# A change to a kernel

A Trainium2 kernel in raw Bass. Each change is traced through the code before it is run; then its result is given, and at the end why.

## The inputs

From the reference program:

~~~python
D_MODEL = 1024
BATCH = 1
SEQ = 1024
DEPTH = 1
GRID_W = 64
N_MIXERS = 3
HEAD_DIM = 64
D_FF = 4 * D_MODEL
D_PLE = 256
NA_HEADS = D_MODEL // HEAD_DIM
NA_KH_MAX = 8
NA_KW = 16
GQA_HEADS = D_MODEL // HEAD_DIM
GQA_KV_HEADS = GQA_HEADS // 4
GQA_GROUP = GQA_HEADS // GQA_KV_HEADS
Q_BLOCK = 128
ROPE_THETA = 10000.0
ML_HEADS = 8
ML_DV = D_MODEL // ML_HEADS
ML_DQK = ML_DV // 2
ML_CHUNK = 64
N_A = (DEPTH + N_MIXERS - 1) // N_MIXERS
N_B = (DEPTH + N_MIXERS - 2) // N_MIXERS
N_C = DEPTH // N_MIXERS
DN_ALPHA = (2 * DEPTH) ** 0.25
DN_BETA = (8 * DEPTH) ** -0.25
EPS = 1e-6
kernel_name = 'hybrid_natten_gqa_mlstm_encoder'
~~~

The reference program's inputs, by name, type and shape:

~~~text
x: float32 [1, 1024, 1024]
p: float32 [1, 1, 1024, 256]
na_w_qkv: float32 [1, 1024, 3072]
na_rpb: float32 [1, 16, 15, 31]
na_w_o: float32 [1, 1024, 1024]
gq_w_qkv: float32 [0, 1024, 1536]
gq_q_norm: float32 [0, 64]
gq_k_norm: float32 [0, 64]
gq_w_o: float32 [0, 1024, 1024]
ml_w_in: float32 [0, 1024, 3104]
ml_b_gates: float32 [0, 32]
ml_norm_g: float32 [0, 1024]
ml_w_o: float32 [0, 1024, 1024]
ln1_g: float32 [1, 1024]
ln1_b: float32 [1, 1024]
w_ff1: float32 [1, 1024, 4096]
w_ff2: float32 [1, 4096, 1024]
ln2_g: float32 [1, 1024]
ln2_b: float32 [1, 1024]
w_ple_gate: float32 [1, 1024, 1024]
w_ple_proj: float32 [1, 256, 1024]
~~~

## The kernel

This version passes the check below. Parts that the changes do not touch are left out, as marked.

~~~python
from contextlib import ExitStack
import numpy as np
import concourse.bass as bass
from concourse import mybir
P = 128
D = 1024
T = 1024
HEAD = 64
HEADS = D // HEAD
PAIRS = HEADS // 2
GRID_W = 64
ROWS = T // GRID_W
# ... lines 13 to 15 left out
KC = D // P
HALF = 512
# ... lines 18 to 29 left out
K_, Q_ = range(2)
# ... lines 31 to 36 left out
GROUP_MMS = KC * len(PASSES)
PAIR_GROUPS = 4
FILL = PAIR_GROUPS * GROUP_MMS
# ... lines 40 to 47 left out
QUARTER = GROUPS // 2
AHEAD_GROUPS = ((K_, 0, 2), (K_, 1, 3), (Q_, 0, 0))
AHEAD_PRODUCTS = GROUP_MMS * len(AHEAD_GROUPS)
KC2 = KC // 2
W_HIGHS, W_LOWS = 2, 4
# ... lines 53 to 81 left out
    at = [(g // UNITS - 1, g % UNITS + UNITS), (g // UNITS, g % UNITS)]
# ... lines 83 to 96 left out
    at = [((jn, gi, h), UNITS * (jn - 1) + GROUP_MMS // STEP_FILL * (gi + 1) + LAG + h)
          for jn in range(PAIRS) for gi in range(PAIR_GROUPS) for h in range(2)]
# ... lines 99 to 109 left out
def build_program(nc, x, p, w_qkv, rpb, w_o, ln1_g, ln1_b, w_ff1, w_ff2, ln2_g, ln2_b, w_gate, w_proj, mask, out):
    with ExitStack() as ctx:
        S = Shared()
        S.raw_at = aligned(nc.sbuf_base)
        S.raw = ctx.enter_context(nc.sbuf_tensor("weight_raw", [P, 4, D], F32))
        S.ident = ctx.enter_context(nc.sbuf_tensor("identity", [P, P], F32))
        S.act_at = aligned(nc.sbuf_base)
        S.act = [ctx.enter_context(nc.sbuf_tensor(f"act_T_{n}", [P, KC, T], F32R)) for n in ("hi", "lo")]
        S.free_at = aligned(nc.sbuf_base)
        KB = 1024
        S.x1_tile = nc.alloc_sbuf_tensor_at("x1_tile", [P, 2, D], F32, offset=S.free_at + 96 * KB)
        S.gate_w = [[nc.alloc_sbuf_tensor_at(f"gate_w_{n}{i}", [P, D], F32R, offset=S.free_at + place * KB)
                     for i, place in enumerate(places)]
                    for n, places in (("hi", (80, 88, 64, 68)), ("lo", (84, 92, 76, 72)))]
        S.ps = [ctx.enter_context(nc.psum_tensor(f"bank{i}", [P, HALF], F32)) for i in range(8)]
        S.oT = nc.dram_tensor("attention_T", [PAIRS, P, T], F32).ap()
        S.v_parts = nc.dram_tensor("v_parts", [PAIRS, P, GROUPS, 2, 2, HEAD], F32)
        S.rpb_rows = nc.dram_tensor("rpb_rows", [GC, HEADS, DR, 3 * GC], F32).ap()
        S.k_first = nc.dram_tensor("first_k", [2, P, T], F32)
        S.q_first = nc.dram_tensor("first_q", [2, P, HALF], F32)
        S.rpb_stored = ctx.enter_context(nc.semaphore("rpb_rows_stored_and_mask_in"))
        S.raw_in, S.wo_in, S.ff_in = ([ctx.enter_context(nc.semaphore(f"{n}_raw_in{i}")) for i in range(4)]
                                      for n in ("qkv", "w_o", "mlp"))
        S.x1 = nc.dram_tensor("x_after_attention", [GROUPS, P, D], F32).ap()
        S.x1T = nc.dram_tensor("x1_transposed", [2, 2, P, KC // 2, HALF], F32).ap()
        S.gated = nc.dram_tensor("gate", [GROUPS, P, D], F32).ap()
        S.embedded = nc.dram_tensor("ple_embedding", [GROUPS, P, D], F32).ap()
        S.y0 = nc.dram_tensor("residual_and_ple", [GROUPS, P, D], F32).ap()
        S.hid = nc.dram_tensor("hidden_combinations", [len(PRODUCTS), UNITS1, P, HALF], F32).ap()
        S.out_stored = ctx.enter_context(nc.semaphore("out_stored"))
        S.embed_stored = [ctx.enter_context(nc.semaphore(f"embed_stored{i}")) for i in range(3)]
        S.wo_hi, S.wo_lo = (ctx.enter_context(nc.semaphore(f"{m}_then_w_o_{n}_done"))
                            for m, n in (("v_operand_sums", "hi"), ("v_block_summed", "lo")))
        S.x1_stored = [ctx.enter_context(nc.semaphore(f"x1_stored{i}")) for i in range(2)]
        S.x11 = nc.alloc_sbuf_tensor_at("x1_T_B11", [P, KC // 2, HALF], F32, offset=S.free_at + 56 * KB)[:, :, :]
        S.whole = [nc.alloc_sbuf_tensor_at(f"x1_T_whole{q}", [P, KC // 2, P], F32, offset=at)[:, :, :]
                   for q, at in enumerate((S.free_at + 120 * KB, S.free_at + 124 * KB - 128))]
        S.x1T_stored = ctx.enter_context(nc.semaphore("x1_T_stored"))
        S.y_full, S.y_free, S.x1_ready, S.x1_turned, S.x1_copied, S.x1_lo, S.gate_hi, S.gate_lo = (
            ctx.enter_context(nc.semaphore(n)) for n in ("y_full", "y_free", "x1_ready", "x1_turned", "x1_T_copied",
                                                         "x1_T_lo_done", "gate_w_hi_done", "gate_w_lo_done"))
        S.block = ctx.enter_context(nc.Block())
        with ExitStack() as first:
            S.w_at = aligned(nc.sbuf_base)
            S.w = [first.enter_context(nc.sbuf_tensor(f"w_qkv_{n}", [P, 2, KC, P], F32R)) for n in ("hi", "lo")]
            S.w_hi, S.w_lo = (first.enter_context(nc.semaphore(f"w_{n}_done")) for n in ("hi", "lo"))
            attention(nc, S, x, w_qkv, rpb, mask, w_o, p, w_proj, ln1_g, ln1_b, w_gate)
        mlp(nc, S, w_ff1, w_ff2, ln2_g, ln2_b, w_gate, out)
def qkv_chunk(w_qkv, kind, offset):
    return bass.AP(w_qkv.tensor, w_qkv.offset + W_COLUMN[kind] + offset, [[3 * D, P], [P * 3 * D, KC], [1, P]])
def token_tile(a, g):
    width = a.shape[-1]
# ... lines 162 to 168 stand in the diff
LN_STEPS = 6
BLOCK_CHUNKS = 4
def load_rows(sp, S, slot, a, row, rows=1, cols=D, column=0):
    width = a.shape[-1]
    src = bass.AP(a.tensor, a.offset + row * width + column, [[width, P], [P * width, rows], [1, cols]])
    return sp.dma_start(S.raw[:, slot, :].rearrange("p (k n) -> p k n", k=rows), src)
def load_gate(sp, S, w_gate, i):
    load_rows(sp, S, 2 + i % 2, w_gate, 2 * i * P, 2, HALF, 0).then_inc(S.ff_in[2 + i % 2], 16)
def gate_high(nc, act, S, i):
    act.wait_ge(S.ff_in[2 + i % 2], 16 * (1 + i // 2))
    nc.scalar.activation(S.gate_w[0][i][:, :], S.raw[:, 2 + i % 2, :], ACT.Copy).then_inc(S.gate_hi, 1)
def gate_low(nc, eng, engine_of, S, i):
    eng.wait_ge(S.gate_hi, i + 1)
    engine_of.tensor_tensor(S.gate_w[1][i][:, :], S.raw[:, 2 + i % 2, :], S.gate_w[0][i][:, :].bitcast(F32),
                            ALU.subtract).then_inc(S.gate_lo, 1)
# ... lines 184 to 202 left out
def x1_high(nc, act, S, t):
    for q in range(2):
        turned = x1_T_tile(S, t, q)[:, :].rearrange("p (i t) -> p i t", i=4)
        act.wait_ge(S.x1_turned, 2 * t + (q + 1))
        if x1_has_parts(t, q):
            nc.scalar.activation(S.act[0][:, 4 * q:4 * q + 4, t * P:(t + 1) * P], turned, ACT.Copy).then_inc(S.x1_copied, 1)
        if t:
            act.wait_ge(S.x1T_stored, 32 * t)
        nc.scalar.activation(S.whole[q], turned, ACT.Copy).then_inc(S.x1_copied, 1)
def x1_low(nc, dve, S, t):
    for q in range(2):
        if x1_has_parts(t, q):
            dve.wait_ge(S.x1_copied, x1_copies(t, q))
            nc.vector.tensor_tensor(S.act[1][:, 4 * q:4 * q + 4, t * P:(t + 1) * P],
                                    x1_T_tile(S, t, q)[:, :].rearrange("p (i t) -> p i t", i=4),
                                    S.act[0][:, 4 * q:4 * q + 4, t * P:(t + 1) * P].bitcast(F32),
                                    ALU.subtract).then_inc(S.x1_lo, 1)
# ... lines 220 to 236 left out
def layer_norm_finish(nc, dve, row, mv, gain, shift, chain, at, deviation, count, ready):
# ... lines 238 to 243 left out
    for h in range(2):
        cols = slice(h * HALF, (h + 1) * HALF)
        part = row[:, cols].rearrange("p (k t) -> p k t", t=P)
        nc.vector.scalar_tensor_tensor(out=part, in0=part, scalar=mv[:, 4:5], in1=shift[:, h * KC // 2:(h + 1) * KC // 2, :],
                                       op0=ALU.mult, op1=ALU.add).then_inc(ready, 1)
def attention(nc, S, x, w_qkv, rpb, mask, w_o, p, w_proj, ln_g, ln_b, w_gate):
    with ExitStack() as ctx:
        def sb(name, shape, dt=F32):
            return ctx.enter_context(nc.sbuf_tensor(name, shape, dt))
        def sem(name):
            return ctx.enter_context(nc.semaphore(name))
# ... lines 255 to 278 left out
        prob_at = aligned(nc.sbuf_base)
# ... lines 280 to 288 left out
        w_added = sem("w_v_added")
# ... lines 290 to 296 left out
        v_full = sem("v_full")
# ... lines 298 to 305 left out
        out_stored, embed_stored = S.out_stored, S.embed_stored
        v_stored = ple_in = [sem(f"v_stored_then_ple_raw_in{i}") for i in range(V_COUNTS)]
        proj_w_hi = v_copied = sem("v_product_copied_then_w_proj_hi_done")
        proj_w_lo = s1_sum = sem("w_v_sum_1_then_w_proj_lo_done")
        p_turned = sem("p_turned")
        p_hi = x_raw = sem("x_raw_copied_then_p_hi_done")
        p_lo = t1_sum = sem("x_sum_1_then_p_lo_done")
        embed_full = sem("embed_full")
        embed_out = sem("embed_out")
        v_in = early_in = [sem(f"v_in_then_attention_early_in{t}") for t in range(2)]
        second_in = ln_in = sem("second_x_chunk_in_then_ln1_in")
        o_in = [sem(f"attention_tile_in{i}") for i in range(2)]
        tile_x_in = [sem(f"x_tile_in{i}") for i in range(2)]
        wo_hi, wo_lo = S.wo_hi, S.wo_lo
        v_operand_sum, v_sum = wo_hi, wo_lo
# ... lines 321 to 328 left out
        chunk_in = [sem(f"chunk_in{k}") for k in range(4)]
        x_first_in, w_first_in = S.raw_in[3], S.raw_in[2]
        first_hi, first_lo = sem("first_w_v_hi_done"), sem("first_w_v_lo_done")
# ... lines 332 to 338 left out
        def at(name, shape, offset, dt=F32):
            return nc.alloc_sbuf_tensor_at(name, shape, dt, offset=offset)
        BLOCK = 4 * KC2 * HALF
# ... lines 342 to 353 left out
        w11, w12, w_sum3, w_sum1 = (raw_and_low(f"w_v{n}", [P, KC2, HALF], place) for n, place in
                                    (("11", S.raw_at), ("12", S.raw_at + BLOCK), ("_sum3", S.w_at + BLOCK),
                                     ("_sum1", pair_places[2] + BLOCK)))
        w_sum2, w_sum4, w22 = w11, w12, w_sum1
        w11_lo = at("w_v11_low", [P, KC2, HALF], pair_places[1], F32R)
        w_kq = [raw_and_low(f"first_w_{n}", [P, KC, P], place) for n, place in (("k", S.w_at + BLOCK), ("q", prob_at))]
        w_kq_hi = [at(f"first_w_{n}_hi", [P, KC, P], place + BLOCK // 2, F32R)
                   for n, place in (("k", S.w_at + BLOCK), ("q", prob_at))]
        v_first = [at(f"v_product1_{i}", [P, HALF], place)[:, :] for i, place in
                   enumerate([inner_at + 4 * HALF * i for i in range(QUARTER - 1)] + [score_at])]
        v_five = at("v_product5", [P, QUARTER, HALF], prob_at + BLOCK)
        v_one_six = at("v_products1_6", [P, QUARTER, HALF], prob_at)
# ... lines 366 to 369 left out
                  7: lambda part, k: (x_sum_hi[0], x_sum3[1])[part][:, k, :],
                  4: lambda part, k: x_sum42[1][:, k, 0:HALF] if part else x_sum_hi[1][:, k, :]}
# ... lines 372 to 382 stand in the diff
            return V_PARTS.index((kind - 2, i)) + 1
        def x_sum_parts(p, k):
            return KC2 * V_SUMS.index(p) + k + 1
# ... lines 386 to 421 left out
        def low_count(kind, jn, pieces=W_LOWS):
            return W_LOWS * (2 * jn + kind - 1) + pieces
        def high_count(kind, jn, pieces=W_HIGHS):
# ... lines 425 to 431 stand in the diff
        def v_second_bank(i):
            return S.ps[(i + 1) % QUARTER][:, :]
# ... lines 434 to 437 left out
        def v_there(n):
            i = n % QUARTER
            return ((v_full, v_done(2, i)), (v_sum, QUARTER + i + 1), (v_sum, 2 * QUARTER + i + 1),
                    (v_full, v_done(4, i)))[n // QUARTER]
# ... lines 442 to 459 left out
            return 2 * k + t + 1
        def w_block(row, c):
# ... lines 462 to 467 stand in the diff
            return proj_ps[u % 2]
        def embed_place(u):
# ... lines 470 to 481 left out
        def _(sp):
            def load_w(kind, offset):
                sp.dma_start(S.raw[:, kind + 1, :].rearrange("p (k n) -> p k n", k=KC),
                             qkv_chunk(w_qkv, kind, offset)).then_inc(S.raw_in[kind], 16)
            def load_bias(h, jn):
                for qr in range(ROWS):
                    r0 = min(max(qr - KH // 2, 0), ROWS - KH)
                    start = (2 * jn + h) * DR * 3 * GC + (r0 - qr + KH - 1) * 3 * GC
                    if qr == 0:
                        sp.wait_ge(bias_ready, 2 * jn + h + 1 if jn else 2)
# ... lines 492 to 494 left out
            def k_twice(par, jn):
                for h in range(2):
                    own, other = slice(HEAD * h, HEAD * (h + 1)), slice(HEAD * (1 - h), HEAD * (2 - h))
                    for part in range(2):
                        if h == 0 and part == 0:
                            sp.wait_ge(proj_free, 2 * PAIR_GROUPS * jn + (4 + 4))
# ... lines 501 to 520 left out
            def load_v(par, jn):
                row = GROUPS * 2 * 2 * HEAD
                sp.dma_start(v_cat[:, par, :, :, :, :].bitcast(F32).rearrange("p g h a d -> p (g h a d)"),
                             bass.AP(S.v_parts, jn * P * row, [[row, P], [1, row]])).then_inc(v_in[par], 16)
            for k in range(KC):
# ... lines 526 to 528 left out
                if k == 1:
                    sp.wait_ge(chunk_in[0], 16)
                if k == 0:
                    sp.dma_start(*x_chunk(k, 0)).then_inc(chunk_in[k], 16)
                    sp.dma_start(*x_chunk(k, 1)).then_inc(x_first_in, 16)
                else:
                    sp.dma_start(*x_chunk(k, None)).then_inc(second_in if k == 1 else chunk_in[k % 4], 16)
                load_w_v(k).then_inc(chunk_in[k % 4] if k else w_first_in, 16)
                if k == 1:
                    load_first_w(K_, 0, KC2).then_inc(S.raw_in[0], 16)
                if k == KC2:
                    load_first_w(K_, KC2, KC2).then_inc(S.raw_in[1], 16)
                if k == KC2 + 1:
                    load_w_block(w_sum1[0], 0, 1).then_inc(s1_sum, 16)
            sp.wait_ge(S.raw_in[1], 16)
            sp.wait_ge(x_turned, x_turns(KC2, 1))
            load_first_w(Q_, 0, KC).then_inc(S.raw_in[1], 16)
# ... lines 546 to 550 left out
            sp.wait_ge(v_full, v_done(2, QUARTER - 1))
            load_w_block(w_sum4[0], 1, 0).then_inc(w_first_in, 16)
            sp.wait_ge(proj_full, 2)
            sp.wait_ge(chunk_in[0], 48)
            load_w_block(w_sum3[0], 0, 0).then_inc(chunk_in[0], 16)
            def store_first(e):
                kind, t, _ = AHEAD_GROUPS[e]
                sp.wait_ge(proj_free, 4 + 2 * (e + 1))
                place, width = (S.q_first, HALF) if kind == Q_ else (S.k_first, T)
                sp.dma_start(bass.AP(place, t * HALF, [[width, P], [P * width, 2], [1, HALF]]),
# ... lines 561 to 566 stand in the diff
                    for rows in (slice(0, HEAD), slice(HEAD, P)):
                        sp.dma_start(k_st[part][rows, 0, :, :].bitcast(F32),
                                     bass.AP(S.k_first, part * P * T, [[T, HEAD], [HEAD * T, 2], [1, T]]))\
# ... lines 570 to 574 left out
                                     bass.AP(S.q_first, (part * P + h * HEAD) * HALF, [[HALF, HEAD], [1, HALF]]))\
                          .then_inc(k_doubled, 16)
            for e in range(len(AHEAD_GROUPS)):
# ... lines 578 to 584 stand in the diff
            sp.wait_ge(S.rpb_stored, 16 * (GC + 1))
            sp.sem_inc(bias_ready, 2)
            for h in range(2):
                load_bias(h, 0)
            load_first()
# ... lines 590 to 601 stand in the diff
            load_v(0, 0)
            for n in range(3 * QUARTER, V_TILES):
                store_v(n)
            for h in range(2):
                load_bias(h, 1)
            def next_w(kind, jn):
                sp.wait_ge(w_hi, high_count(kind, jn - 1))
                sp.wait_ge(w_lo, low_count(kind, jn - 1))
                load_w(kind, jn * P)
            def load_p(th):
                for i in range(4):
                    sp.dma_start(S.raw[:, 2 + th, i * PLE:(i + 1) * PLE], token_tile(p, 4 * th + i)).then_inc(ple_in[2 + th], 16)
# ... lines 614 to 616 left out
            for j in range(LAST):
                if j + 2 < PAIRS:
                    next_w(K_, j + 2)
                if j == LAST - 1:
                    load_p(1)
                    for k in range(PC):
                        if k:
                            sp.wait_ge(w_lo, low_count(K_, LAST))
# ... lines 625 to 635 left out
                if j == LAST - 1:
                    sp.wait_ge(w_lo, low_count(Q_, LAST))
# ... lines 638 to 643 left out
            for n in range(PC):
                sp.wait_ge(proj_w_lo, W_SUMS_1 + n + 1)
# ... lines 646 to 722 left out
        def _(pool):
            nc.gpsimd.memset(S.ident[:, :], 0.0).then_inc(ident_step, 1)
            pool.wait_ge(ident_step, 1)
            nc.gpsimd.affine_select(out=S.ident[:, :], in_=S.ident[:, :], compare_op=ALU.not_equal, fill=1.0,
                                    base=0, pattern=[[-1, P]], channel_multiplier=1).then_inc(ident_step, 1)
            nc.gpsimd.memset(bias_in[:, :, :, :], MASKED).then_inc(ident_step, 1)
# ... lines 729 to 737 stand in the diff
                nc.gpsimd.tensor_tensor(prob[:, u % 4, 0:n], prob[:, u % 4, 0:n],
                                        recip[:, u % 4:u % 4 + 1].to_broadcast([P, n]), ALU.mult).then_inc(prob_ready, 1)
            def bias_parts(h):
# ... lines 741 to 743 left out
            def mask_bias(h, loads):
                pool.wait_ge(bias_loaded[h], loads)
                src, table, inner, _ = bias_parts(h)
                nc.gpsimd.tensor_tensor(inner, src, table, ALU.add)
# ... lines 748 to 750 left out
            def difference(out, a, b, count):
                nc.gpsimd.tensor_tensor(out, a, b, ALU.subtract).then_inc(count, 1)
            def add_w_block(place, row, c, nth):
                if nth:
                    pool.wait_ge(w_added, 16 * nth)
                nc.gpsimd.dma_start(place[:, :, :], w_block(row, c), accum_op=ALU.add).then_inc(w_added, 16)
            def x_sums_second_fourth(k):
# ... lines 758 to 780 stand in the diff
                mask_bias(h, 16 * ROWS)
                copy_bias(h)
            for i in range(W_LOWS):
                split(Q_, 0, i)
# ... lines 785 to 802 left out
            for g in range(STEPS):
# ... lines 804 to 809 left out
                for h in range(2):
                    jn = j + 1 - h
                    if not 0 < jn < PAIRS:
                        continue
                    if s == MASK_STEP[h]:
                        pool.wait_ge(score_done, UNITS * (jn - 1) + (GROUPS * (h + 1) + 2))
# ... lines 816 to 821 left out
            def tile(t, par, nth):
                if t >= 2:
                    pool.wait_ge(o_hi, t + 1)
                    nc.gpsimd.tensor_tensor(o_part[1][:, par, :, :], o_raw[:, par, :, :],
                                            o_part[0][:, par, :, :].bitcast(F32), ALU.subtract).then_inc(o_lo, 1)
                if t - 2 in GATE_SPLIT_TILE:
                    gate_low(nc, pool, nc.gpsimd, S, GATE_SPLIT_TILE.index(t - 2))
# ... lines 829 to 831 left out
        def _(act):
            def split(kind, jn, i):
                part = slice(i * KC // W_HIGHS, (i + 1) * KC // W_HIGHS)
# ... lines 835 to 843 stand in the diff
                act.wait_ge(proj_full, PAIR_GROUPS * jn + (gi + 1))
                nc.scalar.activation(dst[rows, par, h, t * HALF:(t + 1) * HALF], proj_ps[gi % 2][rows, :],
                                     ACT.Copy, scale=Q_SCALE if kind == Q_ else 1.0).then_inc(proj_hi, 1)
            def w_v_high(p, k):
                if p in (1, 2):
# ... lines 849 to 855 stand in the diff
                    .then_inc(first_hi, 1)
            def x_sum_high(p, k):
                if p == 5:
# ... lines 859 to 870 stand in the diff
                act.wait_ge(x_turned, x_turns(k, t))
                if k == 0 and t:
                    act.wait_ge(first_step, 2)
                src = x_chunk_T(k, t)
                nc.scalar.activation(x_raw_dest(k, t), src if k >= KC2 else src[:, :, QUARTER:GROUPS, :], ACT.Copy)\
                    .then_inc(x_raw, 1)
            def first_w_high(kind, i):
                part = slice(i * KC2, (i + 1) * KC2)
                act.wait_ge(*(S.raw_in[1], 32) if kind == Q_ else (S.raw_in[i], 16))
                nc.scalar.activation(w_kq_hi[kind][:, part, :], w_kq[kind][0][:, part, :], ACT.Copy).then_inc(first_hi, 1)
            def first_evac(e):
                kind, _, bank = AHEAD_GROUPS[e]
                act.wait_ge(proj_full, e + 1)
                nc.scalar.activation(kq_place[e][:, 0, :], S.ps[bank][:, :], ACT.Copy,
                                     scale=Q_SCALE if kind == Q_ else 1.0).then_inc(proj_hi, 2)
            def v_copy(p, i):
                if p == 6:
                    act.wait_ge(v_sum, i + 1)
                else:
                    act.wait_ge(v_full, v_done(p, i))
                out, bank = {1: (v_first[i], v_first_bank), 5: (v_five[:, i, :], v_second_bank),
                             6: (v_one_six[:, i, :], v_first_bank)}[p]
                nc.scalar.activation(out, bank(i), ACT.Copy).then_inc(v_copied, 1)
            def v_high(n):
# ... lines 895 to 897 left out
                nc.scalar.activation(v_place_of(n)[:, :, 0, :], v_source(n), ACT.Copy).then_inc(v_hi, 1)
            def x_high(k, t):
                act.wait_ge(x_turned, 2 * k + t + 1)
                nc.scalar.activation(x_dest(0, k, t), x_chunk_T(k, t), ACT.Copy).then_inc(x_hi, 1)
# ... lines 902 to 918 left out
            def out_low(j, h, b):
                act.wait_ge(pv_done, UNITS * j + (GROUPS * h + (5 if b == 0 else 8) + 3))
                act.wait_ge(out_done, 4 * j + (2 * h + b + 1))
                nc.scalar.activation(o_low[0:HEAD, b, :], out_ps[b][HEAD:P, :], ACT.Copy).then_inc(low_done, 1)
            def proj_work(s):
                if s in PROJ_STEP:
# ... lines 925 to 927 left out
                    nc.scalar.activation(S.act[0][:, 2 * k:2 * k + 2, 0:HALF],
                                         S.raw[:, k, :].rearrange("p (h n) -> p h n", h=2), ACT.Copy).then_inc(proj_w_hi, 1)
                for n in p_turns_at(s):
                    act.wait_ge(p_turned, n + 1)
                    nc.scalar.activation(pT_place(0, n), p_bank(n)[:, :], ACT.Copy).then_inc(p_hi, 1)
            def embedded(u):
# ... lines 934 to 938 left out
                nc.scalar.activation(embed_place(u), embed_bank(u)[:, :], ACT.Copy).then_inc(embed_out, 1)
# ... lines 940 to 955 left out
            for k in range(1, KC):
# ... lines 957 to 965 left out
                if k == 1:
                    first_w_high(K_, 0)
                if k == KC2:
                    first_w_high(K_, 1)
                if k < KC - 1:
                    w_v_high(1 + (k + 1) // KC2, (k + 1) % KC2)
# ... lines 972 to 974 left out
                if k > KC2:
                    x_sum_high(5, k - KC2 - 1)
# ... lines 977 to 992 stand in the diff
            for k in range(KC2):
                w_v_high(7, k)
                x_sum_high(7, k)
            for i in range(QUARTER):
                v_copy(6, i)
            for k in range(KC2):
                w_v_high(3, k)
            for k in range(KC2):
                x_sum_high(4, k)
            for k in range(KC2):
                w_v_high(4, k)
# ... lines 1004 to 1033 left out
            def split(t, par, nth):
                act.wait_ge(o_in[par], 16 * (nth + 1))
                act.wait_ge(y_full, 2 * t + 2)
                nc.scalar.activation(o_part[0][:, par, :, :], o_raw[:, par, :, :], ACT.Copy).then_inc(o_hi, 1)
# ... lines 1038 to 1057 left out
        def _(dve):
            def evac(jn, gi, h):
# ... lines 1060 to 1062 left out
                dve.wait_ge(proj_hi, 2 * PAIR_GROUPS * jn + (2 * gi + h + 1))
# ... lines 1064 to 1067 left out
                else:
                    low = nc.vector.tensor_tensor(k_st[1][own, par, h, cols], src, k_st[0][own, par, h, cols].bitcast(F32),
                                                  ALU.subtract)
                low.then_inc(proj_free, 1)
            def w_v_low(p, k):
                dve.wait_ge(first_hi, w_parts(p, k))
                if p == 3:
                    low = nc.vector.scalar_tensor_tensor(out=w_low[p][:, k, :], in0=w_raw[p][:, k, :], scalar=-1.0,
                                                         in1=w_high(p)[:, k, :].bitcast(F32), op0=ALU.mult, op1=ALU.subtract)
                else:
                    low = nc.vector.tensor_tensor(w_low[p][:, k, :], w_raw[p][:, k, :], w_high(p)[:, k, :].bitcast(F32),
                                                  ALU.subtract)
# ... lines 1080 to 1089 stand in the diff
                nc.vector.tensor_tensor(x_sum1_dest(k, t), x_raw_dest(k, t), x_chunk_T(k, t)[:, :, 0:QUARTER, :],
                                        ALU.subtract).then_inc(t1_sum, 1)
            def x_sum_third(k, t):
                dve.wait_ge(x_raw, x_turns(k - KC2, t))
                dest = x_sum3[0][:, k - KC2, :].rearrange("p (g r c) -> p r g c", r=ROWS, c=GC)[:, t * 8:t * 8 + 8, :, :]
                nc.vector.tensor_tensor(dest, dest, x_chunk_T(k, t)[:, :, QUARTER:GROUPS, :], ALU.subtract).then_inc(x3_sum, 1)
            def first_w_low(kind, i):
                part = slice(i * KC2, (i + 1) * KC2)
                dve.wait_ge(first_hi, first_w_parts(kind, i))
                nc.vector.tensor_tensor(w_kq[kind][1][:, part, :], w_kq[kind][0][:, part, :],
                                        w_kq_hi[kind][:, part, :].bitcast(F32), ALU.subtract).then_inc(first_lo, 1)
            def first_evac(e):
                kind, _, bank = AHEAD_GROUPS[e]
                hi, low = (kq_place[e][:, part, :] for part in range(2))
                dve.wait_ge(proj_hi, 2 * (e + 1))
                if kind == Q_:
                    last = nc.vector.scalar_tensor_tensor(out=low, in0=S.ps[bank][:, :], scalar=Q_SCALE, in1=hi.bitcast(F32),
                                                          op0=ALU.mult, op1=ALU.subtract)
                else:
                    last = nc.vector.tensor_tensor(low, S.ps[bank][:, :], hi.bitcast(F32), ALU.subtract)
                last.then_inc(proj_free, 2)
            def v_total(p, i):
                dve.wait_ge(v_full, v_done(p, i))
# ... lines 1113 to 1121 left out
            def v_low(n):
                dve.wait_ge(v_hi, n + 1)
                parts = v_place_of(n)
                nc.vector.tensor_tensor(parts[:, :, 1, :], v_source(n), parts[:, :, 0, :].bitcast(F32),
                                        ALU.subtract).then_inc(v_lo, 1)
# ... lines 1127 to 1129 left out
            def x_low(k, t):
# ... lines 1131 to 1135 left out
                nc.vector.tensor_tensor(x_dest(1, k, t), x_chunk_T(k, t), x_dest(0, k, t).bitcast(F32),
                                        ALU.subtract).then_inc(x_lo, 1)
# ... lines 1138 to 1165 left out
            def out_sum(j, h, b):
# ... lines 1167 to 1169 left out
                nc.vector.tensor_tensor(o_st[HEAD * h:HEAD * (h + 1), b * HALF:(b + 1) * HALF],
                                        out_ps[b][0:HEAD, :], o_low[0:HEAD, b, :], ALU.add).then_inc(out_done, 1)
# ... lines 1172 to 1176 left out
            for k in range(KC):
                x_low(k, 0)
                (x_sum_first if k < KC2 else x_sum_third)(k, 0)
                if k == 1:
                    w_v_low(1, 1)
                x_low(k, 1)
                if k == 0:
                    w_v_low(1, 0)
                (x_sum_first if k < KC2 else x_sum_third)(k, 1)
                if k in (1, KC2):
                    first_w_low(K_, k // KC2)
                if 0 < k < KC - 1:
# ... lines 1189 to 1205 stand in the diff
                x_sum_low(7, k)
            for i in range(QUARTER):
                v_total(6, i)
            for k in range(KC2):
                w_v_low(3, k)
            for k in range(KC2):
                x_sum_low(4, k)
            for i in range(QUARTER):
                v_total(7, i)
            for k in range(KC2):
                w_v_low(4, k)
# ... lines 1217 to 1222 left out
            def early_low(t):
                dve.wait_ge(early_hi, X_SUMS + t + 1)
                nc.vector.tensor_tensor(early_part(1, t)[:, 0:LAST, :], early_raw(t)[:, 0:LAST, :],
                                        early_part(0, t)[:, 0:LAST, :].bitcast(F32), ALU.subtract).then_inc(early_lo, 1)
            def wo_low(n):
                dve.wait_ge(wo_hi, V_OPERAND_SUMS + n + 1)
                nc.vector.tensor_tensor(wo(1, n), S.raw[:, n % 4, :], wo(0, n).bitcast(F32), ALU.subtract).then_inc(wo_lo, 1)
            def proj_low(k):
                dve.wait_ge(proj_w_hi, V_COPIES + k + 1)
                nc.vector.tensor_tensor(S.act[1][:, 2 * k:2 * k + 2, 0:HALF], S.raw[:, k, :].rearrange("p (h n) -> p h n", h=2),
                                        S.act[0][:, 2 * k:2 * k + 2, 0:HALF].bitcast(F32), ALU.subtract).then_inc(proj_w_lo, 1)
            def p_low(n):
                dve.wait_ge(p_hi, X_RAWS + n + 1)
                nc.vector.tensor_tensor(pT_place(1, n), p_bank(n)[:, :], pT_place(0, n).bitcast(F32),
                                        ALU.subtract).then_inc(p_lo, 1)
            def last_low():
                for t in range(2):
                    dve.wait_ge(o_hi, t + 1)
                    nc.vector.tensor_tensor(early_part(1, t)[:, LAST, :], o_st[:, t * P:(t + 1) * P],
                                            early_part(0, t)[:, LAST, :].bitcast(F32), ALU.subtract).then_inc(o_lo, 1)
# ... lines 1243 to 1268 left out
            def tile(t, par, nth):
                row = x1[:, par, :]
                dve.wait_ge(tile_x_in[par], 16 * nth + 16)
                dve.wait_ge(x1_stored[par], 16 * nth + 16)
# ... lines 1273 to 1288 left out
        def _(pe):
            def project(first, last):
                for m in range(first, last):
                    jn, gi, i = m // FILL, m % FILL // GROUP_MMS, m % GROUP_MMS
                    kind, t = gi // 2, gi % 2
                    k, (wp, ap) = i // len(PASSES), PASSES[i % len(PASSES)]
                    if i == 0:
                        pe.wait_ge(proj_free, 2 * PAIR_GROUPS * jn + (2 * gi + 2))
                    if jn == 0 and i == 0:
                        pe.wait_ge(w_lo, low_count(Q_, 0))
                    elif jn and t == 0 and i % (GROUP_MMS // W_LOWS) == 0:
                        pe.wait_ge(w_lo, low_count(kind, jn, i * W_LOWS // GROUP_MMS + 1))
# ... lines 1301 to 1305 left out
            def turn_x(k, t):
# ... lines 1307 to 1312 left out
                if k:
                    pe.wait_ge(x_lo, x_turns(k - 1, t))
                    if k - 1 < KC2:
                        pe.wait_ge(t1_sum, x_turns(k - 1, t))
# ... lines 1317 to 1325 left out
            def v_products(p, i, k, passes=(0, 1, 2)):
# ... lines 1327 to 1332 left out
                if k == KC2 - 1 and (1 in passes if p in (1, 2) else True):
                    mm.then_inc(v_full, 1)
            def first_products(p, i, k, passes=(0, 1, 2)):
# ... lines 1336 to 1344 left out
                if 2 in passes:
                    pe.wait_ge(first_lo, w_parts(p, k))
                else:
                    pe.wait_ge(first_hi, w_parts(p, k))
                v_products(p, i, k, passes)
            def first_project(e, k):
                kind, t, bank = AHEAD_GROUPS[e]
                if e == 2 and k == 0:
                    pe.wait_ge(x3_sum, X_SUMS_3)
                pe.wait_ge(first_lo, first_w_parts(kind, k // KC2))
# ... lines 1355 to 1360 left out
            def v_product(p):
                for k in range(KC2):
                    pe.wait_ge(first_lo, w_parts(p, k))
                    if p in V_SUMS:
                        pe.wait_ge(t_lo, x_sum_parts(p, k))
                    for i in range(QUARTER):
                        if k == 0:
                            if p == 5:
                                if i:
                                    pe.wait_ge(proj_free, 4 + 2 * i)
                                else:
                                    pe.wait_ge(x3_sum, X_SUMS_3)
# ... lines 1373 to 1401 left out
            def weigh_v(par, j, nth, h, k):
                u = GROUPS * h + min(k + 1, GROUPS - 1)
                pe.wait_ge(turned_lo, UNITS * j + (u + 1 + 2))
                if k == 0:
                    if h == 0 and j == 0:
                        pe.wait_ge(v_lo, V_TILES)
                    if h == 0:
                        pe.wait_ge(v_in[par], 16 * nth + 16)
# ... lines 1410 to 1426 left out
            def turn_p_rows(n):
# ... lines 1428 to 1431 left out
                elif n == 1:
                    pe.wait_ge(p_lo, X_SUMS_1 + 1)
# ... lines 1434 to 1439 left out
            def embed(u):
                t, half = divmod(u, 2)
                if u == 0:
                    pe.wait_ge(proj_w_lo, W_SUMS_1 + PC)
# ... lines 1444 to 1568 left out
def mlp(nc, S, w_ff1, w_ff2, ln_g, ln_b, w_gate, out):
    with ExitStack() as ctx:
        def at(name, shape, offset, dt=F32):
            return nc.alloc_sbuf_tensor_at(name, shape, dt, offset=offset)
        def sem(name):
            return ctx.enter_context(nc.semaphore(name))
# ... lines 1575 to 1631 left out
        raw_in = [sem(f"w_ff1_in{i}") for i in range(2)]
        w_sum = sem("w_ff1_sums_done")
# ... lines 1634 to 2691 left out
~~~

## The check

Each version is built for the chip and then run in the instruction-level simulator with its race detector on. The run must end, and the outputs must be finite and agree with the reference within bounds. A version can fail by a data race, a semaphore race, a deadlock, NaN or inf, wrong values, a read of memory that it has not written, or a refusal by the build. The simulator fills memory that was never written with NaN and refuses most reads of bytes that still belong to an earlier tile.

## Change 1, to the kernel above

~~~diff
--- before.py
+++ after.py
@@ -162,7 +162,10 @@
     return bass.AP(a.tensor, a.offset + g * GC * width, [[GRID_W * width, ROWS], [width, GC], [1, width]])
 LAST = PAIRS - 1
 X_RAWS, X_SUMS_1, X_SUMS, W_SUMS_1 = 2 * KC, KC, 4 * KC2, 16
-X_SUMS_3, V_OPERAND_SUMS = KC, 2 * KC2
+X_SUMS_3 = KC
+OPERANDS = [(p, k) for k in range(3) for p in (6, 4)] + [("s2", 0), ("s2", 1), (6, 3), (4, 3), ("s2", 2), ("s2", 3)]\
+    + [("s4", k) for k in range(KC2)]
+V_OPERAND_SUMS = len(OPERANDS)
 V_COPIES, V_TOTALS = 3 * QUARTER, 3 * QUARTER
 V_PARTS = ([(1, 0), (1, 1), (K_ - 2, 0), (1, 2), (1, 3), (2, 0), (K_ - 2, 1), (2, 1), (2, 2), (2, 3), (Q_ - 2, 0), (Q_ - 2, 1)]
            + [(p, k) for p in V_PRODUCTS[2:] for k in range(KC2)])
@@ -372,11 +375,15 @@
         x_sum_raw = {5: lambda k: x_sum1[0][:, k, :], 6: lambda k: x_sum42[0][:, k, HALF:T],
                      7: lambda k: x_sum3[0][:, k, :], 4: lambda k: x_sum42[0][:, k, 0:HALF]}
         w_raw = {1: w11[0], 2: w12[0], 5: w_sum1[0], 6: w_sum2[0], 7: w_sum3[0], 3: w_sum4[0], 4: w22[0]}
-        w_low = {1: w11_lo, 2: w12[1], 5: w_sum1[1], 6: w_sum2[1], 7: w_sum3[1], 3: w_sum4[1], 4: w22[1]}
+        w5_lo = at("w_v_sum1_low", [P, KC2, HALF], prob_at + BLOCK, F32R)
+        w6_lo = at("w_v_sum2_low", [P, KC2, HALF], prob_at, F32R)
+        w_low = {1: w11_lo, 2: w12[1], 5: w5_lo, 6: w6_lo, 7: w_sum3[1], 3: w_sum4[1], 4: w22[1]}
         def w_high(p):
             return w_v_hi[V_PRODUCTS.index(p) % 2]
         def v_done(p, i):
             return QUARTER * V_PRODUCTS.index(p) + i + 1
+        def operand(which, k):
+            return OPERANDS.index((which, k)) + 1
         def w_parts(p, k):
             return V_PARTS.index((p, k)) + 1
         def first_w_parts(kind, i):
@@ -425,7 +432,7 @@
             return W_HIGHS * (2 * jn + kind - 1) + pieces
         def chunk_there(k):
             return chunk_in[k % 4], 16 if k < 2 else 32 if k < 4 else 48 if k < 6 else 64
-        W_SUM_1, W_SUM_2, W_SUM_3, W_SUM_4, W_22 = (w_added, 32), (w_added, 48), (w_added, 80), (w_added, 112), (chunk_in[1], 64)
+        W_SUM_1, W_SUM_3, W_22 = (w_added, 16), (w_added, 32), (chunk_in[1], 64)
         V_LOADED = 16 * (PAIRS // 2)
         def v_first_bank(i):
             return S.ps[4 + i][:, :]
@@ -462,6 +469,11 @@
             return bass.AP(w_qkv.tensor, w_qkv.offset + V_COLUMN + row * KC2 * P * 3 * D + c * HALF,
                            [[3 * D, P], [P * 3 * D, KC2], [1, HALF]])
         w, w_hi, w_lo = S.w, S.w_hi, S.w_lo
+        w_q_first = at("w_q_raw", [P, KC, P], S.w_at + BLOCK + BLOCK // 2)
+        def w_source(kind, jn):
+            if jn == 0:
+                return w_q_first[:, :, :]
+            return S.raw[:, kind + 1, :].rearrange("p (k n) -> p k n", k=KC)
         proj_ps, score_ps, tile_ps, out_ps = S.ps[0:2], S.ps[2:4], S.ps[4:6], S.ps[6:8]
         Q_SCALE = HEAD ** -0.5
         def embed_bank(u):
@@ -561,6 +573,9 @@
                              kq_place[e][:, :, :].bitcast(F32)).then_inc(v_stored[e], 16)
             def load_first():
                 sp.wait_ge(v_full, v_done(7, QUARTER - 1))
+                sp.wait_ge(S.raw_in[Q_], 32)
+                sp.dma_start(w_q_first[:, :, :], qkv_chunk(w_qkv, Q_, 0)).then_inc(S.raw_in[Q_], 16)
+                load_w(K_, P)
                 for e in range(len(AHEAD_GROUPS)):
                     sp.wait_ge(v_stored[e], 16)
                 for part in range(2):
@@ -578,7 +593,8 @@
                 store_first(e)
             for n in range(QUARTER):
                 store_v(n)
-            sp.wait_ge(v_full, v_done(5, QUARTER - 1))
+            sp.wait_ge(first_lo, w_parts(5, KC2 - 1))
+            sp.wait_ge(v_operand_sum, operand("s2", KC2 - 1))
             sp.wait_ge(chunk_in[1], 48)
             load_w_block(w22[0], 1, 1).then_inc(chunk_in[1], 16)
             sp.wait_ge(ident_step, 3)
@@ -590,12 +606,10 @@
             for n in range(QUARTER, 2 * QUARTER):
                 store_v(n)
             sp.wait_ge(v_full, v_done(3, QUARTER - 1))
-            load_w(Q_, 0)
-            load_w(K_, P)
+            sp.wait_ge(S.raw_in[Q_], 48)
+            load_w(Q_, P)
             for n in range(2 * QUARTER, 3 * QUARTER):
                 store_v(n)
-            sp.wait_ge(w_lo, low_count(Q_, 0))
-            load_w(Q_, P)
             for i in range(V_COUNTS):
                 sp.wait_ge(v_stored[i], v_stores(i, 3))
             sp.wait_ge(v_full, v_done(4, QUARTER - 1))
@@ -729,9 +743,8 @@
             def split(kind, jn, i):
                 part = slice(i * KC // W_LOWS, (i + 1) * KC // W_LOWS)
                 pool.wait_ge(w_hi, high_count(kind, jn, i * W_HIGHS // W_LOWS + 1))
-                nc.gpsimd.tensor_tensor(
-                    w[1][:, kind, part, :], S.raw[:, kind + 1, :].rearrange("p (k n) -> p k n", k=KC)[:, part, :],
-                    w[0][:, kind, part, :].bitcast(F32), ALU.subtract).then_inc(w_lo, 1)
+                nc.gpsimd.tensor_tensor(w[1][:, kind, part, :], w_source(kind, jn)[:, part, :],
+                                        w[0][:, kind, part, :].bitcast(F32), ALU.subtract).then_inc(w_lo, 1)
             def normalise(j, u):
                 n = P * len(blocks_of(u % GROUPS))
                 pool.wait_ge(recip_done, X_SUMS_3 + UNITS * j + (u + 1))
@@ -758,23 +771,30 @@
                 pool.wait_ge(x_raw, x_turns(KC2 + k, 1))
                 pool.wait_ge(t1_sum, x_turns(k, 1))
                 difference(x_sum_raw[6](k), x_sum_raw[6](k), x_sum_raw[5](k), v_operand_sum)
-                pool.wait_ge(v_operand_sum, 2 * k + 1)
+                pool.wait_ge(v_operand_sum, operand(6, k))
                 difference(x_sum_raw[4](k), x_sum_raw[4](k), x_sum_raw[6](k), v_operand_sum)
+            def w_sum_second(k):
+                pool.wait_ge(w_added, 16)
+                pool.wait_ge(first_lo, w_parts(1, KC2 - 1))
+                nc.gpsimd.tensor_tensor(w_sum2[0][:, k, :], w11[0][:, k, :], w_sum1[0][:, k, :], ALU.add).then_inc(v_operand_sum, 1)
+            def w_sum_fourth(k):
+                pool.wait_ge(w_first_in, 32)
+                pool.wait_ge(v_operand_sum, operand("s2", k))
+                nc.gpsimd.tensor_tensor(w_sum4[0][:, k, :], w_sum4[0][:, k, :], w_sum2[0][:, k, :], ALU.add).then_inc(v_operand_sum, 1)
             x_sums_second_fourth(0)
-            pool.wait_ge(first_lo, w_parts(1, KC2 - 1))
-            add_w_block(w_sum2[0], 0, 1, 0)
+            pool.wait_ge(s1_sum, 16)
+            add_w_block(w_sum1[0], 1, 1, 0)
             x_sums_second_fourth(1)
-            pool.wait_ge(s1_sum, 16)
-            add_w_block(w_sum1[0], 1, 1, 1)
             x_sums_second_fourth(2)
-            add_w_block(w_sum2[0], 1, 1, 2)
+            w_sum_second(0)
+            w_sum_second(1)
             x_sums_second_fourth(3)
-            pool.wait_ge(w_first_in, 32)
-            add_w_block(w_sum4[0], 0, 1, 3)
+            w_sum_second(2)
+            w_sum_second(3)
             pool.wait_ge(chunk_in[0], 64)
-            add_w_block(w_sum3[0], 0, 1, 4)
-            add_w_block(w_sum4[0], 1, 1, 5)
-            add_w_block(w_sum4[0], 0, 0, 6)
+            add_w_block(w_sum3[0], 0, 1, 1)
+            for k in range(KC2):
+                w_sum_fourth(k)
             pool.wait_ge(v_sum, QUARTER)
             pool.wait_ge(S.rpb_stored, 16 * (GC + 1))
             for h in range(2):
@@ -835,9 +855,9 @@
                 act.wait_ge(S.raw_in[kind], 16 * jn + 16 + (32 if kind == Q_ else 0))
                 if jn:
                     act.wait_ge(proj_full, PAIR_GROUPS * (jn - 1) + 2 * (kind + 1))
-                nc.scalar.activation(w[0][:, kind, part, :],
-                                     S.raw[:, kind + 1, :].rearrange("p (k n) -> p k n", k=KC)[:, part, :],
-                                     ACT.Copy).then_inc(w_hi, 1)
+                else:
+                    act.wait_ge(v_full, v_done(3, QUARTER - 1))
+                nc.scalar.activation(w[0][:, kind, part, :], w_source(kind, jn)[:, part, :], ACT.Copy).then_inc(w_hi, 1)
             def evac(jn, gi, h):
                 par, kind, t = jn % 2, gi // 2, gi % 2
                 dst, rows = (q_st if kind == Q_ else k_st[0]), slice(HEAD * h, HEAD * (h + 1))
@@ -849,7 +869,8 @@
                     chunk = k + KC2 * (p == 2)
                     act.wait_ge(*(chunk_there(chunk) if chunk else (w_first_in, 16)))
                 else:
-                    act.wait_ge(*{5: W_SUM_1, 6: W_SUM_2, 7: W_SUM_3, 3: W_SUM_4, 4: W_22}[p])
+                    act.wait_ge(*{5: W_SUM_1, 6: (v_operand_sum, operand("s2", k)), 7: W_SUM_3,
+                                  3: (v_operand_sum, operand("s4", k)), 4: W_22}[p])
                 if V_PRODUCTS.index(p) >= 2:
                     act.wait_ge(v_full, v_done(V_PRODUCTS[V_PRODUCTS.index(p) - 2], QUARTER - 1))
                 nc.scalar.activation(w_high(p)[:, k, :], w_raw[p][:, k, :], ACT.Copy, scale=-1.0 if p == 3 else 1.0)\
@@ -859,12 +880,12 @@
                     act.wait_ge(t1_sum, x_turns(k, 1))
                     act.wait_ge(v_full, v_done(1, QUARTER - 1))
                 elif p == 6:
-                    act.wait_ge(v_operand_sum, 2 * k + 1)
+                    act.wait_ge(v_operand_sum, operand(6, k))
                 elif p == 7:
                     act.wait_ge(x3_sum, 2 * k + 2)
                     act.wait_ge(v_full, v_done(5, QUARTER - 1))
                 else:
-                    act.wait_ge(v_operand_sum, 2 * k + 2)
+                    act.wait_ge(v_operand_sum, operand(4, k))
                     act.wait_ge(v_full, v_done(6, QUARTER - 1))
                 nc.scalar.activation(x_sum_hi[V_SUMS.index(p) % 2][:, k, :], x_sum_raw[p](k), ACT.Copy).then_inc(t_hi, 1)
             def x_raw_copy(k, t):
@@ -977,16 +998,18 @@
             for i in range(W_HIGHS):
                 first_w_high(Q_, i)
             x_sum_high(5, KC2 - 1)
-            w_v_high(5, 0)
-            first_evac(0)
-            w_v_high(5, 1)
-            first_evac(1)
-            for k in range(2, KC2):
+            for k in range(KC2):
                 w_v_high(5, k)
-            first_evac(2)
-            for k in range(KC2):
+            for e in range(2):
+                first_evac(e)
+            for k in range(2):
                 w_v_high(6, k)
                 x_sum_high(6, k)
+            first_evac(2)
+            for k in range(2, KC2):
+                w_v_high(6, k)
+                x_sum_high(6, k)
+            for k in range(KC2):
                 v_high(k)
             for i in range(QUARTER):
                 v_copy(5, i)
@@ -1080,10 +1103,8 @@
                 low.then_inc(first_lo, 1)
             def x_sum_low(p, k):
                 dve.wait_ge(t_hi, x_sum_parts(p, k))
-                if p == 5:
-                    dve.wait_ge(v_operand_sum, 2 * k + 1)
-                elif p == 6:
-                    dve.wait_ge(v_operand_sum, 2 * k + 2)
+                if p in (5, 6):
+                    dve.wait_ge(v_operand_sum, operand(6 if p == 5 else 4, k))
                 nc.vector.tensor_tensor(x_part[p](1, k), x_sum_raw[p](k), x_part[p](0, k).bitcast(F32),
                                         ALU.subtract).then_inc(t_lo, 1)
             def x_sum_first(k, t):
@@ -1189,17 +1210,21 @@
                     w_v_low(1 + (k + 1) // KC2, (k + 1) % KC2)
             for i in range(W_HIGHS):
                 first_w_low(Q_, i)
+            for k in range(KC2 - 1):
+                x_sum_low(5, k)
+            for k in range(KC2):
+                w_v_low(5, k)
+            for e in range(2):
+                first_evac(e)
+            x_sum_low(5, KC2 - 1)
             for k in range(2):
-                x_sum_low(5, k)
-                w_v_low(5, k)
-                first_evac(k)
-            for k in range(2, KC2):
-                x_sum_low(5, k)
-                w_v_low(5, k)
-            first_evac(2)
-            for k in range(KC2):
                 w_v_low(6, k)
                 x_sum_low(6, k)
+            first_evac(2)
+            for k in range(2, KC2):
+                w_v_low(6, k)
+                x_sum_low(6, k)
+            for k in range(KC2):
                 v_low(k)
             for k in range(KC2):
                 w_v_low(7, k)
~~~

### Trace

1. Hunks in order.
- Constants: `OPERANDS` numbers 16 Pool steps in place of `2 * KC2` = 8; `V_OPERAND_SUMS` follows.
- `w5_lo` at `prob_at + BLOCK` and `w6_lo` at `prob_at`, 8 KiB each, replace the in-place lows of products 5 and 6. `operand()` added.
- `W_SUM_1` is 16, `W_SUM_3` is 32; `W_SUM_2` and `W_SUM_4` go.
- `w_q_first` at `S.w_at + BLOCK + BLOCK // 2`; `w_source`.
- `load_first`: first Q and second K weights are loaded after product 7.
- w22 load: waits on `first_lo` and `"s2"`. The later Q/K loads are reshuffled.
- Pool: `split` uses `w_source`; S2 and S4 become Pool adds.
- ACT: `split`, `w_v_high`, `x_sum_high` waits; order around `first_evac`.
- DVE: `x_sum_low` waits; order around `first_evac`.

2. Counts of `v_operand_sum`. Pool order is sums(0), sums(1), sums(2), s2(0), s2(1), sums(3), s2(2), s2(3), s4(0..3). `OPERANDS` gives (6,0)=1, (4,0)=2, ... (4,2)=6, s2 0,1 = 7,8, (6,3)=9, (4,3)=10, s2 2,3 = 11,12, s4 = 13..16. The list matches the issue order, and `wo_low` starts at `V_OPERAND_SUMS + n + 1` = 17, which keeps the shared semaphore straight.

3. `w_added`: `add_w_block(w_sum1[0], 1, 1, 0)` brings 16, and `add_w_block(w_sum3[0], 0, 1, 1)` waits 16 and brings 32. `W_SUM_1` and `W_SUM_3` agree. The former nth=1 add needed `s1_sum` 16; the new nth=0 add has that wait in front of it.

4. Values. Formerly sum2 = w11 + block(0,1) + block(1,1). Now `w_sum2` = `w11` + `w_sum1`, and `w_sum1` is block(0,1) + block(1,1): the same sum. Formerly sum4 = block(1,0) + (0,1) + (1,1) + (0,0); now block(1,0) + sum2, also the same. The adds are fp32 in SBUF, legal on GpSimd.

5. Does a low overwrite a raw that Pool still needs? S2 reads `w_sum1[0]` and S4 reads `w_sum2[0]`, so their lows move to `prob_at`. The w22 load into the `w_sum1` bytes waits `first_lo` for (5,3) and `operand("s2", 3)` = 12: ACT, DVE and Pool are all finished with that raw. Closed.

6. `v_five[:, i, :]` lies over slot i of `w5_lo`. `v_copy(5, 0)` waits `v_done(5, 0)`, issued at k=3, i=0. PE then still reads slot 3 for i=1..3, but slot 0 was last read at k=0. Slot 3 is overwritten only after `v_done(5, 3)`, the last group. The Trainium skill's TensorEngine page states that matmuls complete in program order, so this holds. `v_one_six` over `w6_lo` works alike through `v_sum`.

7. What lay at `prob_at` before `w6_lo`? `w_kq` "q" is placed at `prob_at`, [P, KC, P] = 4 KiB, and its high at `prob_at + BLOCK // 2`. So `w6_lo` slots 0 and 1 cover the first Q weights and slots 2 and 3 their highs. PE reads these for `first_project(2, k)`. DVE now runs `w_v_low(6, 0)` and `w_v_low(6, 1)` before `first_evac(2)`. Their waits are `first_hi` from `w_v_high(6, k)`, which carries `v_done(2, 3)` and `operand("s2", k)`; ACT's earlier evacuations carry only `proj_full` 1 and 2. None is `proj_full` 3. The PE order of product 2 against the third ahead group is in left-out lines, so this stays a strong suspicion without a printed closing line.

8. `w_q_first`: `S.w` is hi 8 KiB at `w_at` and lo 8 KiB at `w_at + 8 KiB`, so lo of Q starts at +12 KiB, exactly `w_q_first`. `split` on Pool writes `w[1][:, Q_, part]` over its own input element by element. `w_sum3` held +8..+16 KiB, and `load_first` waits `v_done(7, QUARTER - 1)`, after PE has used its low. `S.raw_in[Q_]`: earlier loads give 32, the new one 48; ACT waits 16 + 32 = 48 at jn=0, and SP waits 48 before `load_w(Q_, P)`. Counts agree.

9. `load_w(K_, P)` in `load_first` writes `S.raw[:, 1, :]`, since K_ is 0 and the slot is `kind + 1`. `S.raw` is 4 slots of 4 KiB at `raw_at`. `w11` sits at `S.raw_at` with [P, KC2, HALF] = 8 KiB, so slot 1 (bytes 4096..8191) is `w11` k=2 and k=3. `w_sum2` is `w11`. Who still reads `w_sum2[0][:, 2:4, :]` at that point?
- ACT `w_v_high(6, k)` and DVE `w_v_low(6, k)`: finished before product 6.
- Pool `w_sum_fourth(2)` and `w_sum_fourth(3)`: these read `w_sum2[0][:, k, :]`, a reader that did not exist before.

10. Is Pool's S4 read ordered before that load? SP waits `v_done(7, 3)`, `S.raw_in[Q_]` 32, earlier `operand("s2", 3)` = 12, `first_lo` for (5,3), `rpb_stored`, and its own `bias_ready`. Nothing reaches 15 or 16 of `v_operand_sum`. Backwards from `v_done(7, 3)`: PE waits `first_lo` (7,3) and `t_lo`; ACT's `w_v_high(7, k)` waits `w_added` 32. That count is the completion of the `w_sum3` DMA, which Pool issues before `w_sum_fourth(0)`. The four S4 adds come later in Pool order, so the count says nothing about them. The waits for `operand("s4", k)` sit in `w_v_high(3, k)`, which ACT issues after `w_v_high(7, ...)`, `x_sum_high(7, ...)` and `v_copy(6, ...)`; product 3 follows product 7. No printed edge takes S4 to SP.

11. The old code loaded K after `v_done(3, QUARTER - 1)`, and product 3 consumes S4, so that wait used to cover Pool. The new placement at product 7 lost it. The later `load_w(Q_, P)` into slot 2, over `w_sum4`, still follows `v_done(3, 3)` and is safe.

12. Deadlock glance: product 5 at i=3 waits `proj_free` 10 from `first_evac(2)`, which now follows two steps of product 6. Those need `v_done(2, 3)` and Pool sums 1 to 8, none depending on product 5. No cycle. `x_sum_low(5, 3)` after `first_evac(1)` keeps the `t_lo` order.

13. Weighing: the DMA of the second K weights writes the bytes of `w_sum2` k=2,3 with no order against Pool's `w_sum_fourth(2)` and `(3)`. The `w6_lo` write over the first Q weights is a second unordered pair, probable and possibly met earlier, and of the same kind. If timing were kind the numbers would be right, but the race detector should object. A data race is forecast.

Verdict before the run: it fails with a data race (chance of passing: 17 in 100).

### Result

The version read memory that it had not written, or went out of bounds.

~~~text
RuntimeError: Attempt to read data for sbuf tensor first_w_q_lo_95 (id: 76) accessed memory that's potentially conflicting with
  - w_v_sum2_low_105 (line 343, 
~~~

## Trying a fix

Step 7 names it: the message, cut after "line 343,", pairs `first_w_q_lo_95` with `w_v_sum2_low_105` at `prob_at`. `w_v_low(6, 0)` must follow `proj_full` 3. Putting DVE's `first_evac(2)` first supplies that through `proj_hi` 6. Steps 9 to 11 need `operand("s4", 3)` before `load_w(K_, P)`.

~~~diff
--- before.py
+++ after.py
@@ -576,4 +576,5 @@
                 sp.wait_ge(S.raw_in[Q_], 32)
                 sp.dma_start(w_q_first[:, :, :], qkv_chunk(w_qkv, Q_, 0)).then_inc(S.raw_in[Q_], 16)
+                sp.wait_ge(v_operand_sum, operand("s4", KC2 - 1))
                 load_w(K_, P)
                 for e in range(len(AHEAD_GROUPS)):
@@ -1218,9 +1219,6 @@
                 first_evac(e)
             x_sum_low(5, KC2 - 1)
-            for k in range(2):
-                w_v_low(6, k)
-                x_sum_low(6, k)
             first_evac(2)
-            for k in range(2, KC2):
+            for k in range(KC2):
                 w_v_low(6, k)
                 x_sum_low(6, k)
~~~

The first Q weights' last matmul now reaches DVE through `proj_full` 3 and `proj_hi` 6 before any `w6_lo` write. SP waits for count 16, after Pool's last read of `w_sum2`. Counts are unchanged, and Pool's S4 adds need only loads that SP issued earlier, so no cycle appears. What occupied `prob_at + BLOCK` before `w5_lo`, and where `kq_place` lies, stand in left-out lines; a further overlap there is the main risk. Chance of passing: 66 in 100.

The patched version passed the check.

The run confirms that the named conflict is gone; the patched version was not run on a chip. Moving DVE's `first_evac(2)` is a cure. It gives up the overlap of two low steps with the third ahead group. No run tested the `load_w(K_, P)` wait alone. "need only loads that SP issued earlier" is false: `w_sum_fourth` also waits for `operand("s2", k)`, a Pool add behind `first_lo`.

## Why change 1 failed

The deciding rule comes from the check: most reads of bytes that now belong to another tile are refused, and this matmul's read of the first Q weights was. Before change 1, product 6's low was written over its own raw tile, away from the first Q weights. A chip could give wrong values: the Trainium skill's overview says engines synchronise only through semaphores, so PE could multiply by the wrong weights.

The trace in hindsight. Step 7 reached the pair, down to "None is `proj_full` 3", then left it as a suspicion. Printed lines supported more. `V_PARTS` puts both Q parts after `(2, 3)`, and `first_project` waits for them and for `X_SUMS_3`. That points to product 2 finishing first, though PE's issue order is left out. Between `first_evac(1)` and `w_v_low(6, 0)`, DVE has only `x_sum_low(5, KC2 - 1)`, which waits for no ahead group.

Step 13 went wrong. It ranked this pair behind the K load, though it conceded that it was "possibly met earlier", and forecast a data race. The overlap is between two differently named tiles, and the check states that it refuses most such reads. The result was that refusal, not the forecast data race, and it comes before product 7.

The K load against `w_sum_fourth(2)` and `(3)` in steps 9 to 11 has no printed ordering in the failing version, but no run shows it as a fault. The patched version orders it by the wait for `operand("s4", KC2 - 1)`.

To carry over. When a new tile is laid over operands of another matmul group, find the wait proving that group's last read before the first write, and check whether reordered evacuations still supply it. Where the overlap is between differently named tiles, this check can refuse the stale read, so a data race is not the only failure to forecast.
